# A change to a kernel

A Trainium2 kernel in raw Bass. Each change is traced through the code before it is run; then its result is given, and at the end why.

## The inputs

From the reference program:

~~~python
D_MODEL = 2048
BATCH = 1
SEQ = 512
DEPTH = 1
HEAD_DIM = 128
HEADS_PER_GROUP = 4
ATTN_GROUPS = ((128, 1), (512, 4), (2048, 16))
N_ATTN_HEADS = HEADS_PER_GROUP * len(ATTN_GROUPS)
ATTN_OUT_WIDTH = HEADS_PER_GROUP * HEAD_DIM
HQ = N_ATTN_HEADS * HEAD_DIM
SSM_WIDTH = D_MODEL // 2
SSM_GROUP = 16
SSM_GROUPS = SSM_WIDTH // SSM_GROUP
SSM_STATE = 64
D_FF = -(-8 * D_MODEL // (3 * 256)) * 256
IN_SIZES = (HQ, HQ, HQ, SSM_WIDTH, D_MODEL, D_MODEL)
IN_WIDTH = sum(IN_SIZES)
IN_SPLITS = tuple(int(i) for i in np.cumsum(IN_SIZES)[:-1])
EPS = 1e-6
DT_MIN = 1e-3
DT_MAX = 1e-1
kernel_name = 'hybrid_dilated_attn_s5_gated'
_drawn_inputs = setup_inputs
def setup_inputs(seed: int = 0) -> dict:
    key = jax.random.key(seed)
    ks = jax.random.split(key, 24)
    def nrm(k, shape, scale):
        return jax.random.normal(k, shape, jnp.float32) * scale
    def gain(k, n):
        return 1.0 + 0.02 * jax.random.normal(k, (DEPTH, n), jnp.float32)
    g, p, c = SSM_GROUPS, SSM_STATE, SSM_GROUP
    return {
        'x': nrm(ks[0], (BATCH, SEQ, D_MODEL), 1.0),
        'norm_mix_pre': gain(ks[1], D_MODEL),
        'w_in': nrm(ks[2], (DEPTH, D_MODEL, IN_WIDTH), D_MODEL ** -0.5),
        'w_attn_up': nrm(ks[3], (DEPTH, ATTN_OUT_WIDTH, D_MODEL), ATTN_OUT_WIDTH ** -0.5),
        'ssm_a_re': -0.5 + 0.01 * jax.random.normal(ks[4], (DEPTH, g, p), jnp.float32),
        'ssm_a_im': jnp.pi * jnp.arange(p, dtype=jnp.float32)[None, None, :] + 0.01 * jax.random.normal(ks[5], (DEPTH, g, p), jnp.float32),
        'ssm_log_dt': jax.random.uniform(ks[6], (DEPTH, g), jnp.float32, math.log(DT_MIN), math.log(DT_MAX)),
        'ssm_b_re': nrm(ks[7], (DEPTH, g, p, c), (2 * c) ** -0.5),
        'ssm_b_im': nrm(ks[8], (DEPTH, g, p, c), (2 * c) ** -0.5),
        'ssm_c_re': nrm(ks[9], (DEPTH, g, c, p), (2 * p) ** -0.5 * 4.0),
        'ssm_c_im': nrm(ks[10], (DEPTH, g, c, p), (2 * p) ** -0.5 * 4.0),
        'ssm_d': nrm(ks[11], (DEPTH, SSM_WIDTH), 1.0),
        'w_glu_v': nrm(ks[12], (DEPTH, SSM_WIDTH, D_MODEL), SSM_WIDTH ** -0.5),
        'w_glu_g': nrm(ks[13], (DEPTH, SSM_WIDTH, D_MODEL), SSM_WIDTH ** -0.5),
        'w_out': nrm(ks[14], (DEPTH, D_MODEL, D_MODEL), D_MODEL ** -0.5),
        'norm_mix_post': gain(ks[15], D_MODEL),
        'norm_ffn_pre': gain(ks[16], D_MODEL),
        'w_ffn_gate': nrm(ks[17], (DEPTH, D_MODEL, D_FF), D_MODEL ** -0.5),
        'w_ffn_up': nrm(ks[18], (DEPTH, D_MODEL, D_FF), D_MODEL ** -0.5),
        'w_ffn_down': nrm(ks[19], (DEPTH, D_FF, D_MODEL), D_FF ** -0.5),
        'norm_ffn_post': gain(ks[20], D_MODEL),
    }
def setup_inputs(seed=0):
    import zlib
    import numpy as np
    out = dict(_drawn_inputs(seed))
    spreads = {}
    factors = {'ssm_a_re': 8.0, 'norm_mix_post': 3.352, 'norm_ffn_pre': 3.499, 'norm_ffn_post': 4.975}
    for name, (base, spread) in spreads.items():
        noise = np.random.default_rng([zlib.crc32(name.encode()), seed]).standard_normal(out[name].shape)
        drawn = base * np.exp(spread * noise) if base else spread * noise
        out[name] = __import__('jax').numpy.asarray(drawn.astype(out[name].dtype))
    for name, factor in factors.items():
        out[name] = (out[name] * factor).astype(out[name].dtype)
    return out
~~~

## The kernel

This version passes the check below. Parts that the changes do not touch are left out, as marked.

~~~python
from contextlib import ExitStack
import math
import concourse.bass as bass
from concourse import mybir
F32 = mybir.dt.float32
F32R = mybir.dt.float32r
ALU = mybir.AluOpType
ACT = mybir.ActivationFunctionType
AX = mybir.AxisListType.X
P = 128
SEQ = 512
D = 2048
CLS = SEQ // P
KT = D // P
# ... lines 15 to 24 left out
NST = 64
# ... lines 26 to 34 left out
GS_COL = GA_COL + D
# ... lines 36 to 64 left out
def build(nc, A, out):
    ctx = ExitStack()
    with ctx:
        def sem(name):
            return ctx.enter_context(nc.semaphore(name))
# ... lines 70 to 83 left out
        stat = at_kb("stat", 98.75, [P, 3, CLS])
        smx = at_kb("smx", 98.875, [P, 3, 5])
        gain_rows = at_kb("gain_rows", 99, [2 * KT, P])
        sq_part = at_kb("sq_part", 99, [P, 4, CLS])
        x_tok = at_kb("x_tok", 100, [P, CLS, D])
        x_sq = at_kb("x_sq", 132, [P, D])
# ... lines 90 to 120 left out
        t_q = [at_kb(f"t_q{q}", kb, [P, 16, P]) for q, kb in enumerate((177, 116, 100, 108))]
        h_r = [at_kb(f"h_r{s}", kb, [P, OG, 2, P]) for s, kb in enumerate((185, 124, 128))]
        y_tok = [at_kb(f"y_tok{q}", kb, [P, L, P]) for q, kb in enumerate((140, 177, 181, 120))]
# ... lines 124 to 130 left out
        o_t = at_kb("o_t", 132, [P, CLS, D])
        x2 = at_kb("x2", 164, [P, CLS, D])
        gain_b = at_kb("gain_b", 196, [P, D])
# ... lines 134 to 144 left out
        f_t = at_kb("f_t", 188, [P, 2, 2, SEQ])
        p1_s = at_kb("p1_s", 204, [P, 2 * P])
        u2_s = at_kb("u2_s", 205, [P, 2 * P])
        q_s = at_kb("q_s", 206, [P, 2 * P])
        f_raw = at_kb("f_raw", 196, [P, 4, SEQ])
        f_hi = [at_kb(f"f_hi{i}", kb, [P, SEQ], F32R) for i, kb in enumerate((180, 188))]
        f_lo = [at_kb(f"f_lo{i}", kb, [P, SEQ], F32R) for i, kb in enumerate((182, 190))]
        e_hi = at_kb("e_hi", 132, [P, 4, 1024], F32R)
        e_lo = at_kb("e_lo", 148, [P, 4, 1024], F32R)
        ef_hi = at_kb("ef_hi", 164, [P, 4, SEQ], F32R)
        ef_lo = at_kb("ef_lo", 172, [P, 4, SEQ], F32R)
        o_gain = at_kb("o_gain", 0, [P, CLS, D])
        x2_b = at_kb("x2_b", 32, [P, CLS, D])
        o_sq = at_kb("o_sq", 100, [P, 4, SEQ])
        gain_o = at_kb("gain_o", 108, [P, D])
        gs_both = [at_kb(f"gs_both{i}", kb, [P, KT // 2, 2, 2 * P], F32R) for i, kb in enumerate((100, 116, 144))]
        gs_hi, gs_lo = ([t[:, :, i, :] for t in gs_both] for i in range(2))
        gs_tmp = [at_kb(f"gs_tmp{i}", kb, [P, KT // 4, 2 * P]) for i, kb in enumerate((177, 181, 185, 132))]
        mix_raw_b = at_kb("mix_raw_b", 191.75, [P, 4, 1024])
        mix_hi_b = at_kb("mix_hi_b", 161, [P, 2, 1024], F32R)
        mix_lo_b = at_kb("mix_lo_b", 169, [P, 2, 1024], F32R)
        mix_t_sum = at_kb("mix_t_sum", 177, [P, KT // 2, P])
        sg = [at_kb(f"sg{i}", kb, [P, 2, SEQ]) for i, kb in enumerate((181, 185))]
        mix_p1 = at_kb("mix_p1", 189, [P, 2 * P])
        mix_u2 = at_kb("mix_u2", 190, [P, 2 * P])
        mix_q = at_kb("mix_q", 140, [P, 2 * P])
        au_c = at_kb("au_c", 132, [P, 2, SEQ])
        gl_c = at_kb("gl_c", 136, [P, 2, SEQ])
# ... lines 173 to 178 stand in the diff
                         sums_both):
                self.first, self.g0, self.slot0, self.used, self.used_b = first, g0, slot0, used, used_b
                self.raws, self.hi, self.lo, self.t_sum, self.p1, self.u2, self.q = raws, hi, lo, t_sum, p1, u2, q
                self.x_hi, self.x_lo = ([x[:, k1, quad[0]], *sums, x[:, k1, quad[1]], x[:, k2, quad[0]],
                                         x[:, k2, quad[1]]] for x, sums in ((a_hi, sums_hi), (a_lo, sums_lo)))
                self.x_both = {1: [sums_both[0][:, k] for k in range(KT // 2)],
                               3: [sums_both[2][:, k] for k in range(KT // 2)],
                               6: [a_both[:, :, KT // 2 + k, quad[1]] for k in range(KT // 2)]}
                self.x_both[2] = [sums_both[1][:, k] for k in range(KT // 2)]
                self.x_both[4] = [a_both[:, :, k, quad[1]] for k in range(KT // 2)]
                if g0:
                    self.x_both[0] = [a_both[:, :, k, quad[0]] for k in range(KT // 2)]
                    self.x_both[5] = [a_both[:, :, KT // 2 + k, quad[0]] for k in range(KT // 2)]
            def at(self, g, j):
                return 4 * g + (self.first + j - 4 * self.g0)
            def times7(self, g, j):
                return 28 * g + 7 * (self.first + j - 4 * self.g0)
            def slot(self, j, p):
                return (7 * j + p + self.slot0) % 4
            def blocks(self, j):
                r = self.raws[j % 2][:, :, :].rearrange("p s (k f n) -> p (s k) f n", f=2, n=P)
                return {(kh, f): r[:, 8 * kh:8 * kh + 8, f, :] for kh in range(2) for f in range(2)}
        def two(t):
            return [t[:, i, :] for i in range(2)]
        MIX = Units(0, 0, 0, B_WO // 4 + V_EXTRA, 0, (raw, mix_raw_b), two(w_hi) + two(mix_hi_b), two(w_lo) + two(mix_lo_b),
                    mix_t_sum, mix_p1, mix_u2, mix_q, [t[:, :, :] for t in gs_hi], [t[:, :, :] for t in gs_lo],
                    [t[:, :, :, :].rearrange("p k a n -> p k (a n)") for t in gs_both])
        FFN = Units(MIX_UNITS, 1, 2, (B_FF + 16) // 4 + V_EXTRA + MIX_UNITS // 2, MIX_UNITS // 2, (raw, raw_b),
                    two(w_hi) + two(w_hi_b), two(w_lo) + two(w_lo_b), t_sum, p1_s, u2_s, q_s,
                    [s_hi[:, i] for i in (2, 0, 1)], [s_lo[:, i] for i in (2, 0, 1)],
                    [s_both[:, i].rearrange("p k a n -> p k (a n)") for i in (2, 0, 1)])
        ps = ctx.enter_context(nc.psum_tensor("ps", [P, 8, 512], F32))
        def pair(p):
            return ps[:, 2 * p:2 * p + 2, :].rearrange("p b n -> p (b n)")
        u_d = nc.dram_tensor("u_d", [L, SSM, NCH], F32, kind="Internal").ap()
        g_d = nc.dram_tensor("g_d", [OCT, P, OG * 2 * P], F32, kind="Internal").ap()
        h_d = nc.dram_tensor("h_d", [OCT, P, OG * 2, (L + 1) * CH], F32, kind="Internal").ap()
        au_d = nc.dram_tensor("au_d", [P, KT, SEQ], F32, kind="Internal").ap()
        gl_d = nc.dram_tensor("gl_d", [P, KT, SEQ], F32, kind="Internal").ap()
        m_d = nc.dram_tensor("m_d", [P, KT, SEQ], F32, kind="Internal").ap()
        x2_d = nc.dram_tensor("x2_d", [P, CLS * D], F32, kind="Internal").ap()
        f_d = nc.dram_tensor("f_d", [DKT, P, SEQ], F32, kind="Internal").ap()
        k_d = nc.dram_tensor("k_d", [SSM, KPAD], F32, kind="Internal").ap()
        landed = [sem(f"landed{s}") for s in range(4)]
        hi_ready = sem("hi_ready")
        lo_ready = sem("lo_ready")
        piece_done = sem("piece_done")
        x_in = [sem(f"x_in{c}") for c in range(CLS)]
        par_in = sem("par_in")
        c_in = sem("c_in")
        gain_in = sem("gain_in")
        b_in = sem("b_in")
        dp_in = sem("dp_in")
        skip_in = sem("skip_in")
        mix_sq = sem("mix_sq")
        ffn_sq = sem("ffn_sq")
        const = sem("const")
        pool_step = sem("pool_step")
        dve_step = sem("dve_step")
        warm = sem("warm")
        gain_tr = sem("gain_tr")
        gain_ready = sem("gain_ready")
        par_tr = sem("par_tr")
        par_banks = sem("par_banks")
        par_act = sem("par_act")
        par_dve = sem("par_dve")
        sq_done = sem("sq_done")
        rstd_in = sem("rstd_in")
        rstd_sqrt = sem("rstd_sqrt")
        scaled = sem("scaled")
        turned = sem("turned")
        turned_hi = sem("turned_hi")
        turned_lo = sem("turned_lo")
        u_copied = sem("u_copied")
        u_stored = [sem(f"u_stored{s}") for s in range(2)]
        tab_ready = sem("tab_ready")
        h_stored = sem("h_stored")
        zero_stored = sem("zero_stored")
        k_bank = sem("k_bank")
# ... lines 258 to 369 left out
        def split_hi(act, m, quads):
# ... lines 371 to 373 left out
            elif m in (B_WO + 30, B_WO + 31) or (m in (B_U + 4, B_U + 5) and quads == 0):
                act.wait_ge(piece_done, m - 3)
            elif m >= 2:
# ... lines 377 to 386 left out
        def piece_f(pe, m, quads, banks, x_hi, x_lo, kt0, first, last, halfway=None, halves=False):
# ... lines 388 to 390 left out
            for k in range(4):
                for f in range(2):
                    cols = slice(f * P, f * P + P)
# ... lines 394 to 403 left out
        def piece_f_half(pe, m, h, wh, wl, kt0, first, halfway=None):
# ... lines 405 to 407 left out
            toks = slice(2 * P * h, 2 * P * h + 2 * P)
            for k in range(4):
                for f in range(2):
                    cols = slice(f * P, f * P + P)
# ... lines 412 to 443 left out
        def last_mix_pieces(pe):
            for c in range(CLS):
                toks = slice(c * P, c * P + P)
                o = ps[:, c, :]
                for i in range(4):
# ... lines 449 to 452 left out
                    for k in range(2):
                        kt = 8 + 2 * i + k
                        nc.tensor.matmul(o, a_hi[:, kt, toks], wh[:, k, :], start=False, stop=False)
                        nc.tensor.matmul(o, a_hi[:, kt, toks], wl[:, k, :], start=False, stop=False)
                        mm = nc.tensor.matmul(o, a_lo[:, kt, toks], wh[:, k, :], start=False, stop=i == 3 and k == 1)
# ... lines 458 to 461 left out
        def piece_v(pe, m, quads, banks, kt0, first, last):
# ... lines 463 to 465 left out
            for k in range(4):
                for c in range(CLS):
                    o = ps[:, 2 * banks + c // 2, 256 * (c % 2):256 * (c % 2) + 256]
                    toks = slice(c * P, c * P + P)
# ... lines 470 to 476 left out
        def piece_v_wide(pe, m, k2, first, last):
# ... lines 478 to 480 left out
            for k in range(2):
                for c in range(CLS):
                    o = ps[:, 4 + c, :]
                    toks = slice(c * P, c * P + P)
# ... lines 485 to 488 left out
        def piece_t(pe, m, quads, bank0, x_hi, x_lo, kt0, first, last, before=None, done=None):
# ... lines 490 to 492 left out
            for c in range(CLS):
                if before:
                    before(c)
                toks = slice(c * P, c * P + P)
# ... lines 497 to 505 left out
        def load_f(sp, n, groups, kt):
# ... lines 507 to 509 left out
            sp.dma_start(f_raw[:, n % 4, :], f_d[bass.ds(kt, 1)].rearrange("k p n -> p (k n)")).then_inc(f_in[n % 4], 16)
# ... lines 511 to 571 left out
        def unit_zw(j, half):
            b = 4 * ((j + 1) % 2)
            return ps[:, b + 2:b + 4, quad[half]]
# ... lines 575 to 636 left out
        def piece_d(pe, n, groups, first, last, bank_free=None):
# ... lines 638 to 642 left out
            for c in (2, 3, 0, 1) if n == 0 else range(CLS):
                toks = slice(c * P, c * P + P)
# ... lines 645 to 650 left out
                    mm = nc.tensor.matmul(o, f_lo[n % 2][:, toks], wh[:, d, :], start=False, stop=last)
                    if last and (c < CLS - 1 or d == 0):
                        mm.then_inc(down, 1)
            mm.then_inc(piece_done, 1)
        def end_pieces(pe, n):
            for c in range(CLS):
                toks = slice(c * P, c * P + P)
                for d in range(2):
                    o = ps[:, 2 * c + d, :]
                    for i in range(4):
                        if c == 0 and d == 0:
                            pe.wait_ge(lo_ready, B_DN + n + i + 1)
                            pe.wait_ge(f_lo_ready, F0 + n + i + 1)
                        wh = e_hi[:, i, :].rearrange("p (d n) -> p d n", n=512)[:, d, :]
                        wl = e_lo[:, i, :].rearrange("p (d n) -> p d n", n=512)[:, d, :]
                        nc.tensor.matmul(o, ef_hi[:, i, toks], wh, start=False, stop=False)
                        nc.tensor.matmul(o, ef_hi[:, i, toks], wl, start=False, stop=False)
                        mm = nc.tensor.matmul(o, ef_lo[:, i, toks], wh, start=False, stop=i == 3)
                    mm.then_inc(down, 1)
        def w_tiles(w, row_tiles, rows0, cols0, n):
            return w[bass.ds(rows0, row_tiles * P), bass.ds(cols0, n)].rearrange("(k p) n -> p k n", p=P)
        w_in, w_up = A["w_in"][0], A["w_attn_up"][0]
        w_gv, w_gg, w_out = A["w_glu_v"][0], A["w_glu_g"][0], A["w_out"][0]
        w_fg, w_fu, w_fd = A["w_ffn_gate"][0], A["w_ffn_up"][0], A["w_ffn_down"][0]
        x_cls = A["x"][0].rearrange("(j c) d -> c j d", c=CLS)
        out_cls = out[0].rearrange("(j c) d -> c j d", c=CLS)
        block = ctx.enter_context(nc.Block())
        @block.sync
# ... lines 679 to 685 stand in the diff
            for gh in range(2):
                sp.dma_start(a_raw[:, 1, NST * gh:NST * gh + NST],
                             A["ssm_a_im"][0].rearrange("(q a e) p -> a q e p", q=4, a=2)[gh]).then_inc(par_in, 16)
            for ri, name in enumerate(("ssm_c_re", "ssm_c_im")):
                sp.dma_start(c_raw[:, ri, :, :, :].rearrange("p k a n -> p (k a) n"),
                              A[name][0].rearrange("(k e) c p -> (e c) k p", e=8)).then_inc(c_in, 16)
            for k in range(4, 16):
                load(sp, B_U + k, 0, w_in, 4, 4 * P * (k % 4), U_COL + 256 * (k // 4), 256)
            for pr in range(2):
                for g in range(2):
                    for k in range(8):
                        load(sp, B_QKV[pr] + 8 * g + k, 0, w_in, 4, 4 * P * (k % 4),
                             512 * g + HQ * (k // 4) + 256 * pr, 256)
                for k in range(8):
                    load_wide_v(sp, B_QKV[pr] + 16 + k, 2 * P * k, 2 * HQ + 256 * pr)
                for k in range(12):
                    load(sp, B_QKV[pr] + 24 + k, 0, w_in, 4, 4 * P * (k % 4),
                         512 * 2 + HQ * (k // 4) + 256 * pr, 256)
            for k in range(8):
                load(sp, B_G0 + k, 0, w_in, 4, 4 * P * (k % 4), (GA_COL, GS_COL)[k // 4], 256)
            for k in range(8):
                load(sp, B_AU + k, 0, w_up, 4, 0, 256 * k, 256)
            for it in range(8):
                for k in range(4):
                    load(sp, B_Y0 + 4 * it + k, 0, (w_gv, w_gg)[k // 2], 4, 4 * P * (k % 2), 256 * it, 256)
            with sp.Fori(0, 3) as g:
                for j in range(4):
                    load_unit(sp, MIX, g, j, w_in, 512 * g + (GA_COL, GS_COL)[j % 2] + 256 * (j // 2 + 1))
# ... lines 714 to 719 left out
            for k in range(16):
                load(sp, B_FF + k, 0, (w_fg, w_fu)[k // 4 % 2], 4, 4 * P * (k % 4), 256 * (k // 8), 256)
            with sp.Fori(1, FFG) as g:
                for j in range(4):
                    load_unit(sp, FFN, g, j, (w_fg, w_fu)[j % 2], 512 * g + 256 * (j // 2))
            for n in range(DKT):
                if n == 0:
                    sp.wait_ge(unit_lo, LO0 + 7 * UNITS - 7)
                load_f(sp, n, 0, n)
                load(sp, B_DN + n, 0, w_fd, 1, P * n, 0, 1024)
            with sp.Fori(0, FFG) as i:
                for k in range(4):
                    load_f(sp, DKT + k, i, sp.snap(4 * i + k))
                    load(sp, B_DN + DKT + k, i, w_fd, 1, 4 * P * i + P * k, 1024, 1024)
            for c in range(CLS):
                parts = 4 if c == CLS - 1 else 2
                for h in range(parts):
                    cols = slice(D // parts * h, D // parts * (h + 1))
                    sp.wait_ge(out_ready, 2 * c + h + 1)
                    sp.dma_start(out_cls[c][:, cols], x2_b[:, c, cols]).then_inc(stored, 16)
            sp.wait_ge(stored, 16 * (2 * CLS + 2))
        def turn_bank(n):
            return ps[:, 2 + n % 6, 0:2 * P]
        def pe_turn_half(pe, h, kts, chunks=(0, 1)):
            for kt in kts:
                n = KT * h + kt
                if n >= 6:
                    pe.wait_ge(turned_lo, n - 5)
# ... lines 748 to 755 stand in the diff
                    mm.then_inc(turned, 1)
        def mid_bank(n):
            return ps[:, 2 + (n + 2) % 6, 0:2 * P]
        def pe_mid_turn(pe, h, kts):
            for kt in kts:
                n = KT * h + kt
                if n == 0:
                    pe.wait_ge(o_copied, START + 3)
                if n in (4, 5):
                    pe.wait_ge(mix_gained, n - 1)
# ... lines 766 to 773 stand in the diff
        def pe_mid_piece(pe, k, h, halfway=None):
            pe.wait_ge(turned_lo, 2 * KT + KT * h + 4 * k + 4)
            piece_f_half(pe, B_FF + k, h, *kept(B_FF + k), 4 * k, k == 0 and h == 0, halfway)
        def pe_params(pe):
            pe.wait_ge(par_in, 64)
            for ri in range(2):
                nc.tensor.transpose(ps[:, 7, ri * HG:ri * HG + HG], a_raw[:, ri, :], ident[0:HG, 0:HG])
            nc.tensor.matmul(ps[:, 7, P:2 * P], hot[:, :], hot[:, :], start=True, stop=True).then_inc(par_tr, 1)
            pe.wait_ge(c_in, 32)
            for ri in range(2):
                for k in range(4):
                    mm = nc.tensor.transpose(ps[:, 4 + ri, k * P:k * P + P],
                                             c_raw[:, ri, k, :, :].rearrange("p a b -> p (a b)"), ident[:, :])
            mm.then_inc(par_tr, 1)
        def pe_lags(pe, b):
            pe.wait_ge(tab_ready, b + 1)
            if b == 0:
                pe.wait_ge(k_bank, 1)
            else:
                pe.wait_ge(g_copied, b)
            for gh in range(2):
                ph = slice(NST * gh, NST * gh + NST)
                for e in range(OG):
                    for ri in range(2):
                        mm = nc.tensor.matmul(
                            ps[32 * e:32 * e + CH, 6 + gh, 0:P],
                            b_bar[ph, ri, OG * b + e, :],
                            hc[ph, b % 4, e, ri, 0:L, :].rearrange("p k o -> p (k o)"),
                            start=ri == 0, stop=ri == 1)
# ... lines 803 to 811 left out
        def pe_tables(pe, half, k):
            if 1 <= k <= 8:
                (pe_lags, pe_inputs_turned)[(k - 1) % 2](pe, 4 * half + (k - 1) // 2)
# ... lines 815 to 839 left out
        def pe_scores(pe, pr, t):
# ... lines 841 to 846 left out
            qs = slice(c * P, c * P + P)
# ... lines 848 to 855 left out
        def pe_attention(pe, pr, next_piece=None):
            n0 = 8 * pr
            for t in range(2, 8 + 3):
# ... lines 859 to 871 left out
                if t >= 3:
# ... lines 873 to 876 left out
                    es = slice(h * P, h * P + P)
# ... lines 878 to 903 left out
        def pe_outputs(pe, b):
# ... lines 905 to 919 left out
            for e in range(OG):
                for ri in range(2):
                    for gh in range(2):
                        ph = slice(NST * gh, NST * gh + NST)
# ... lines 924 to 934 left out
        def _(pe):
# ... lines 936 to 989 left out
            for k in range(8):
# ... lines 991 to 997 left out
                elif k < 6:
# ... lines 999 to 1054 left out
            def down_bank_free(c, d):
                if c >= 2:
                    pe.wait_ge(c21_made, START + UNITS - 1)
                    pe.wait_ge(c11_read, START + UNITS - 1)
                    pe.wait_ge(zw_made, START + UNITS - 1)
                    pe.wait_ge(q_made, START + UNITS - 1)
                elif c == 0:
                    pe.wait_ge((c11_read, q_made)[d], START + UNITS)
                else:
                    pe.wait_ge((zw_made, c21_made)[d], START + UNITS)
            for h in range(2):
                for k in range(4):
                    piece_d(pe, DKT * h + k, 0, k == 0, False, None if k else
                            (lambda c, d: pe.wait_ge(out_gained, 2 * c + d + 1)) if h else down_bank_free)
                with pe.Fori(1, FFG - 1) as i:
                    for k in range(4):
                        piece_d(pe, DKT * h + k, i, False, False)
                if h == 0:
                    for k in range(4):
                        piece_d(pe, DKT - 4 + k, 0, False, k == 3)
            end_pieces(pe, 2 * DKT - 4)
        def act_turn_half(act, h, kts):
            for kt in kts:
                act.wait_ge(turned, KT * h + kt + 1)
                nc.scalar.activation(a_hi[:, kt, 2 * P * h:2 * P * h + 2 * P], turn_bank(KT * h + kt), ACT.Copy,
                                     scale=gain_t[:, 0, kt:kt + 1]).then_inc(turned_hi, 1)
        def act_mid_turn(act, h, kts):
            for kt in kts:
                act.wait_ge(turned, KT * (2 + h) + kt + 1)
# ... lines 1084 to 1094 stand in the diff
            if d == 3:
                if c < CLS - 1:
                    act.wait_ge(mixed, c + 1)
                else:
                    act.wait_ge(piece_done, B_FF)
            if n:
                act.wait_ge(mix_sq, n)
            nc.scalar.activation(sq_t[:, :], ps[:, 4 * (1 - d % 2) + c, :], ACT.Square,
                                 accum_out=sq_part[:, d, c:c + 1]).then_inc(mix_sq, 1)
        def act_x2_square(act, c):
            act.wait_ge(x2_ready, c + 1)
            nc.scalar.activation(o_t[:, c, :], x2[:, c, :], ACT.Square,
                                 accum_out=stat[:, 0, c:c + 1]).then_inc(sq_done, 1)
        def act_mid_root(act, n, c):
            act.wait_ge(rstd_in, CLS + n + 1)
            nc.scalar.activation(stat[:, 1, c:c + 1], stat[:, 1, c:c + 1], ACT.Sqrt).then_inc(rstd_sqrt, 1)
        def act_tables(act, half, k):
            if k in (3, 5, 7, 9):
                b = 4 * half + (k - 3) // 2
                act.wait_ge(g_made, b + 1)
                if b >= 1:
                    act.wait_ge(g_stored, 16 * b)
                nc.scalar.activation(g_st[:, :, :, :].rearrange("p a b n -> p (a b n)"), pair(3),
                                     ACT.Copy).then_inc(g_copied, 1)
                act.wait_ge(g_copied, b + 1)
                act.dma_start(g_d[b], g_st[:, :, :, :].rearrange("p a b n -> p (a b n)")).then_inc(g_stored, 16)
            if k == 10:
                act.wait_ge(k_copied, 4 * half + 4)
                for e in range(OG):
                    dst = bass.AP(tensor=k_d.tensor, offset=(group(4 * half, 0, e) * CH) * KPAD + (L - 1) * CH,
# ... lines 1125 to 1144 left out
        def act_exp(act, pr, t):
            act.wait_ge(negmax, 8 * pr + t + 1)
            nc.scalar.activation(sc[:, t % 3, :], sc[:, t % 3, :], ACT.Exp, bias=smx[:, t % 3, 2:3],
                                 scale=SCALE, accum_out=smx[:, t % 3, 3:4]).then_inc(exped, 1)
# ... lines 1149 to 1171 left out
        def _(act):
            for i, name in enumerate(("norm_mix_pre", "norm_ffn_pre")):
# ... lines 1174 to 1176 left out
            nc.scalar.activation(smx[:, 1, 0:1], smx[:, 0, 0:1], ACT.Sqrt)
# ... lines 1178 to 1274 left out
            def gate_sum_hi(c, i):
                act.wait_ge(gs_made, 4 * c + i + 1)
                kts = slice(4 * c, 4 * c + 4)
# ... lines 1278 to 1317 left out
            def mix_product(g, j, p, first, last):
# ... lines 1319 to 1321 left out
                elif not last:
# ... lines 1323 to 1329 left out
                if p == 4:
# ... lines 1331 to 1335 left out
                    elif not (isinstance(g, int) and g == 0):
# ... lines 1337 to 1342 left out
                if p == 6:
# ... lines 1344 to 1346 left out
                    elif not (isinstance(g, int) and g == 0):
# ... lines 1348 to 1440 left out
            def act_product(g, j, p, last):
# ... lines 1442 to 1444 left out
                elif j < 3:
                    operand_hi(act, FFN, g, j + 1, p - 4)
                elif not last:
                    operand_hi(act, FFN, g + 1, 0, p - 4)
                elif p < 6:
# ... lines 1450 to 1490 left out
            def last_square(n, c, d):
                if n >= 4:
                    act.wait_ge(ffn_sq, n - 3)
                nc.scalar.activation(o_sq[:, n % 4, :], ps[:, 2 * c + d % 2, :], ACT.Square,
                                     accum_out=sq_part[:, d, c:c + 1]).then_inc(ffn_sq, 1)
            def last_root(c):
                act.wait_ge(rstd_in, CLS + 9 + c)
                nc.scalar.activation(stat[:, 1, c:c + 1], stat[:, 1, c:c + 1], ACT.Sqrt).then_inc(rstd_sqrt, 1)
# ... lines 1499 to 1518 left out
                down_hi(act, k, 0)
            for k in range(4):
                n = 2 * DKT - 4 + k
                end_split_hi(act, k, B_DN + n)
                f_split_hi(act, n, 0, ef_hi[:, k, :])
            for c in range(CLS):
                for d in (2, 3):
                    act.wait_ge(down, 7 + 2 * c + d - 1)
                    last_square(6 + 2 * c + d, c, d)
                last_root(c)
        chain = [0]
        @block.vector
        def _(dve):
            def link(ins):
                chain[0] += 1
                ins.then_inc(dve_step, 1)
                dve.wait_ge(dve_step, chain[0])
            tt, ts, stt = nc.vector.tensor_tensor, nc.vector.tensor_scalar, nc.vector.scalar_tensor_tensor
            def dve_turn_half(h, kts):
                cols = slice(2 * P * h, 2 * P * h + 2 * P)
                for kt in kts:
                    dve.wait_ge(turned_hi, KT * h + kt + 1)
                    stt(a_lo[:, kt, cols], turn_bank(KT * h + kt), gain_t[:, 0, kt:kt + 1], a_hi[:, kt, cols].bitcast(F32),
                        ALU.mult, ALU.subtract).then_inc(turned_lo, 1)
            def dve_mid_turn(h, kts):
                cols = slice(2 * P * h, 2 * P * h + 2 * P)
                for kt in kts:
                    dve.wait_ge(turned_hi, KT * (2 + h) + kt + 1)
                    stt(a_lo[:, kt, cols], mid_bank(KT * h + kt), gain_t[:, 1, kt:kt + 1], a_hi[:, kt, cols].bitcast(F32),
# ... lines 1548 to 1557 stand in the diff
                    dve.wait_ge(k_made, b + 1)
                    if b == 4:
                        dve.wait_ge(k_stored, 16 * OG)
                    st = k_st[:, b % 4 // 2, :, b % 2, :]
                    link(nc.vector.tensor_copy(st, ps[:, 6:8, 0:P]))
                    i = 4 * (b // 2) + b % 2
                    tt(st[:, :, 0:CH], st[:, :, 0:CH], d_blk[:, i:i + 3:2, :], ALU.add).then_inc(k_copied, 1)
            def dve_qkv(pr, first=1, between=None):
                for i in range(first, 37):
                    split_lo(dve, B_QKV[pr] + i, 0)
                    if i in (9, 17, 33):
                        g = (9, 17, 33).index(i)
                        nc.vector.tensor_copy(k_t[:, g, :, :].rearrange("p h n -> p (h n)"),
                                              pair(1)).then_inc(k_act, 1)
                    if between:
                        between(i)
            def dve_scores(pr, t):
                h, c, n = t // CLS, t % CLS, 8 * pr + t
                s = t % 3
                if n == 0:
                    dve.wait_ge(h_stored, 16 * OCT)
                    dve.wait_ge(g_stored, 16 * OCT)
                dve.wait_ge(scores, n + 1)
                if t % CLS == 0:
                    dve.wait_ge(bias_ready, 2 * pr + h + 1)
                if t >= 3 or pr:
                    dve.wait_ge(probs_t, n - 2 if t >= 3 else 8 * pr)
                link(nc.vector.tensor_tensor_reduce(
                    out=sc[:, s, 0:512], in0=pair(t % 2)[:, 0:512],
                    in1=bias[:, h, 3 - c:7 - c, :].rearrange("p a b -> p (a b)"), scale=1.0, scalar=-3e38,
                    op0=ALU.add, op1=ALU.max, accum_out=smx[:, s, 0:1]))
                nc.vector.tensor_tensor_reduce(
                    out=sc[:, s, 512:768], in0=pair(t % 2)[:, 512:768],
                    in1=bias[:, h, 7:9, :].rearrange("p a b -> p (a b)"), scale=1.0, scalar=smx[:, s, 0:1],
                    op0=ALU.add, op1=ALU.max, accum_out=smx[:, s, 1:2]).then_inc(biased, 1)
                dve.wait_ge(biased, n + 1)
                ts(smx[:, s, 2:3], smx[:, s, 1:2], -SCALE, None, ALU.mult).then_inc(negmax, 1)
            def dve_norm(pr, t):
                s = t % 3
                dve.wait_ge(exped, 8 * pr + t + 1)
                link(nc.vector.reciprocal(smx[:, s, 4:5], smx[:, s, 3:4]))
                ts(sc[:, s, :], sc[:, s, :], smx[:, s, 4:5], None, ALU.mult).then_inc(normed, 1)
# ... lines 1600 to 1605 left out
            def dve_attention(pr, next_m=None):
                n0 = 8 * pr
                for t in range(2, 8 + 4):
# ... lines 1609 to 1612 left out
                    if t >= 4:
                        h, c, n = (t - 4) // CLS, (t - 4) % CLS, n0 + t - 4
                        dve.wait_ge(heads_hi, n + 1)
                        qs = slice(c * P, c * P + P)
# ... lines 1617 to 1635 left out
            nc.vector.memset(smx[:, 0, 0:1], 1.0).then_inc(warm, 1)
# ... lines 1637 to 1653 left out
            def steps_and_angles():
# ... lines 1655 to 1657 left out
                link(ts(pen[:, :], ps[:, 7, P:2 * P], -BIG, BIG, ALU.mult, ALU.add))
                tt(r(RE), r(ARE), r(DT), ALU.mult).then_inc(par_dve, 1)
                link(tt(r(TH), r(AIM), r(DT), ALU.mult))
                link(ts(r(T0), r(TH), 1.0 / TWO_PI, ROUND, ALU.mult, ALU.add))
                link(ts(r(T1), r(T0), ROUND, None, ALU.subtract))
# ... lines 1663 to 1665 left out
                link(ts(r(ANG), r(T2), 3.1415925, -3.1415925, ALU.min, ALU.max))
                link(ts(r(T3), r(ANG), -1.0, None, ALU.mult))
                link(tt(r(T3), r(T3), r(ANG), ALU.max))
                ts(r(CANG), r(T3), -1.0, math.pi / 2, ALU.mult, ALU.add).then_inc(par_dve, 1)
            def powers():
# ... lines 1671 to 1679 left out
                link(ts(r(T0), lam[:, 1, 0, :], -1.0, None, ALU.add))
# ... lines 1681 to 1688 left out
            def skips():
                dve.wait_ge(skip_in, 16 * OG)
                link(nc.vector.tensor_reduce(e16[:, :], ident[:, :].rearrange("p (j o) -> p o j", j=4)[:, 0:CH, :],
                                             AX, ALU.add))
# ... lines 1693 to 1717 left out
            def dve_outputs(b):
                dve.wait_ge(y_made, b + 1)
                for gh in range(2):
                    ph = slice(NST * gh, NST * gh + NST)
                    half = slice(NST * (b % 2), NST * (b % 2) + NST)
                    ins = nc.vector.tensor_copy(
                        y_tok[b // 2][ph, :, half].rearrange("p l (e o) -> p e l o", o=CH),
# ... lines 1725 to 1747 left out
            def gate_sums(c, step):
                t = gs_tmp
                n = 4 * c
                kts, far = slice(4 * c, 4 * c + 4), slice(8 + 4 * c, 12 + 4 * c)
# ... lines 1752 to 1835 left out
            def mix_product(g, j, p, first, last):
# ... lines 1837 to 1844 left out
                if p == 2:
# ... lines 1846 to 1848 left out
                    elif not first:
# ... lines 1850 to 1887 left out
            def out_gain(d):
# ... lines 1889 to 1891 left out
                cols = slice(512 * d, 512 * d + 512)
                b = 4 * (1 - d % 2)
                tt(o_t[:, :, cols], ps[:, b:b + 4, :], gain_b[:, cols].unsqueeze(1).broadcast_to([P, CLS, 512]),
# ... lines 1895 to 1922 left out
            mrg_split_lo(3)
            mrg_split_lo(4)
            mrg_split_lo(5)
            for k in range(3, 32):
                if k in (28, 29):
                    kept_split_lo(dve, B_WO + k)
                else:
                    split_lo(dve, B_WO + k, 0)
                if k in (9, 17, 25):
                    out_gain((k - 9) // 8)
            for m in (B_FF, B_FF + 1):
                kept_split_lo(dve, m)
            def mix_gain(c):
                dve.wait_ge(mix_sq, 12 + c + 1)
                cols = slice(3 * SEQ, 4 * SEQ)
                tt(o_t[:, c, cols], ps[:, c, :], gain_b[:, cols], ALU.mult).then_inc(mix_gained, 1)
                link(nc.vector.tensor_reduce(stat[:, 0, c:c + 1], sq_part[:, :, c], AX, ALU.add))
                ts(stat[:, 1, c:c + 1], stat[:, 0, c:c + 1], 1.0 / D, EPS, ALU.mult, ALU.add).then_inc(rstd_in, 1)
            def mix_root(n, c):
                dve.wait_ge(rstd_sqrt, CLS + n + 1)
                link(nc.vector.reciprocal(stat[:, 2, c:c + 1], stat[:, 1, c:c + 1]))
            def mix_residual(c):
                dve.wait_ge(mix_gained, c + 1)
                stt(x2[:, c, :], o_t[:, c, :], stat[:, 2, c:c + 1], x2[:, c, :], ALU.mult, ALU.add
                    ).then_inc(x2_ready, 1)
            def x2_mean(c):
                dve.wait_ge(sq_done, CLS + c + 1)
                ts(stat[:, 1, c:c + 1], stat[:, 0, c:c + 1], 1.0 / D, EPS, ALU.mult, ALU.add).then_inc(rstd_in, 1)
# ... lines 1951 to 1957 stand in the diff
            dve.wait_ge(x_again, 16)
            mix_residual(0)
            mix_gain(1)
            mix_root(1, 1)
            mix_residual(1)
            x2_mean(0)
            x2_scale(2, 0)
            mix_gain(2)
            mix_root(3, 2)
            mix_residual(2)
            x2_mean(1)
            x2_scale(4, 1)
            mix_gain(3)
            dve_mid_turn(0, range(4))
            mix_root(5, 3)
            mix_residual(3)
            dve_mid_turn(0, range(4, 8))
            x2_mean(2)
            split_lo(dve, B_FF + 2, 0)
# ... lines 1977 to 1985 stand in the diff
                tt(o_gain[:, c, cols], ps[:, 2 * c + d % 2, :], gain_o[:, cols], ALU.mult).then_inc(out_gained, 1)
            def sum_split_lo(n):
                dve.wait_ge(sum_hi, n + 1)
                if n < 3:
                    tt(s_lo[:, n], s_tmp[:, (3, 0, 2)[n]], s_hi[:, n].bitcast(F32), ALU.subtract).then_inc(sum_lo, 1)
                else:
                    tt(a_lo[:, k1, quad[1]], s_tmp[:, 1], a_hi[:, k1, quad[1]].bitcast(F32), ALU.subtract
                       ).then_inc(sum_lo, 1)
            def sums(k):
                t = [s_tmp[:, i] for i in range(4)]
                if k == 1:
                    link(tt(t[0], a_hi[:, k1, quad[1]].bitcast(F32), a_lo[:, k1, quad[1]].bitcast(F32), ALU.add))
                if k == 2:
                    link(tt(t[1], a_hi[:, k2, quad[1]].bitcast(F32), a_lo[:, k2, quad[1]].bitcast(F32), ALU.add))
                if k == 3:
                    link(tt(t[1], t[0], t[1], ALU.add))
                if k == 4:
                    link(tt(t[2], a_hi[:, k1, quad[0]].bitcast(F32), a_lo[:, k1, quad[0]].bitcast(F32), ALU.add))
                if k == 5:
                    tt(t[3], t[1], t[2], ALU.subtract).then_inc(sum_made, 1)
                    dve.wait_ge(sum_made, 1)
                if k == 6:
                    tt(t[0], t[2], t[0], ALU.subtract).then_inc(sum_made, 1)
                if k == 7:
                    sum_split_lo(0)
                if k == 9:
                    sum_split_lo(1)
                if k == 10:
# ... lines 2014 to 2129 left out
            def last_mean(c):
                dve.wait_ge(ffn_sq, 10 + 2 * c)
                link(nc.vector.tensor_reduce(stat[:, 0, c:c + 1], sq_part[:, :, c], AX, ALU.add))
                ts(stat[:, 1, c:c + 1], stat[:, 0, c:c + 1], 1.0 / D, EPS, ALU.mult, ALU.add).then_inc(rstd_in, 1)
            def finish(c, parts):
                dve.wait_ge(rstd_sqrt, CLS + 9 + c)
                link(nc.vector.reciprocal(stat[:, 2, c:c + 1], stat[:, 1, c:c + 1]))
                dve.wait_ge(out_gained, 10 + 2 * c)
                dve.wait_ge(x2_back, 16)
                for h in range(parts):
                    cols = slice(D // parts * h, D // parts * (h + 1))
                    stt(x2_b[:, c, cols], o_gain[:, c, cols], stat[:, 2, c:c + 1], x2_b[:, c, cols], ALU.mult,
# ... lines 2142 to 2172 left out
        def _(pool):
            steps = [0]
            def link(ins):
                steps[0] += 1
                ins.then_inc(pool_step, 1)
                pool.wait_ge(pool_step, steps[0])
            tt, ts = nc.gpsimd.tensor_tensor, nc.gpsimd.tensor_scalar
# ... lines 2180 to 2188 left out
            pool.wait_ge(x_in[CLS - 1], 16)
            for ri, name in enumerate(("ssm_b_re", "ssm_b_im")):
# ... lines 2191 to 2204 left out
            for ri, (s0, s1, op) in enumerate(((0, 1, ALU.subtract), (1, 0, ALU.add))):
# ... lines 2206 to 2208 left out
            def power(lo, n, src):
# ... lines 2210 to 2213 left out
                for ri, (x, y, op) in enumerate(((br, bi, ALU.subtract), (bi, br, ALU.add))):
# ... lines 2215 to 2224 left out
            ts(scan_a[:, 1, :, 0], lam[:, L, 1, :], -1.0, None, ALU.mult)
            link(nc.gpsimd.tensor_copy(scan_a[:, 1, :, 1], lam[:, L, 1, :]))
            def tables(half):
                for q in range(4):
                    b = 4 * half + q
                    g0 = OG * b
                    if half and q == 0:
# ... lines 2232 to 2234 left out
                    gs = slice(g0, g0 + OG)
                    for dst, pw, src, n, signs in ((bl, lam_r, b_bar, L, (ALU.subtract, ALU.add)),
# ... lines 2237 to 2243 left out
                        for ri, (x, y) in enumerate(((xr, xi), (xi, xr))):
# ... lines 2245 to 2261 left out
            def biases(pr):
                for h in range(2):
# ... lines 2264 to 2277 left out
                    ts(u7, u7, -slope(2 * pr + h) / SCALE, None, ALU.mult)
                    ts(bias[:, h, 7, :], bias[:, h, 7, :], -slope(HEADS + 2 * pr + h) / SCALE, None, ALU.mult)
                    ts(bias[:, h, 8, :], bias[:, h, 8, :], -slope(2 * HEADS + 2 * pr + h) / SCALE, None, ALU.mult
# ... lines 2281 to 2339 left out
            for it in range(1, 8):
                kts = slice(2 * it, 2 * it + 2)
# ... lines 2342 to 2357 left out
            pool.dma_start(x2[:, :, :], A["x"][0].rearrange("(j c) d -> j c d", c=CLS)).then_inc(x_again, 16)
            pool.wait_ge(x2_ready, CLS)
            pool.dma_start(x2_d, x2[:, :, :].rearrange("p c d -> p (c d)")).then_inc(x2_spilled, 16)
# ... lines 2361 to 2366 left out
def kernel(**inputs):
# ... lines 2368 to 2377 left out
    out = nc.dram_tensor("out_0", (1, SEQ, D), _mybir.dt.float32, kind="ExternalOutput").ap()
# ... lines 2379 to 2381 left out
~~~

## The check

Each version is built for the chip and then run in the instruction-level simulator with its race detector on. The run must end, and the outputs must be finite and agree with the reference within bounds. A version can fail by a data race, a semaphore race, a deadlock, NaN or inf, wrong values, a read of memory that it has not written, or a refusal by the build. The simulator fills memory that was never written with NaN and refuses most reads of bytes that still belong to an earlier tile.

## Change 1, to the kernel above

~~~diff
--- before.py
+++ after.py
@@ -173,6 +173,7 @@
         def by_kt(t):
             return t.rearrange("p (k n) -> p k n", n=P)
         quad = [slice(0, 2 * P), slice(2 * P, 4 * P)]
+        col_half = [slice(0, D // 2), slice(D // 2, D)]
         k1, k2 = slice(0, KT // 2), slice(KT // 2, KT)
         class Units:
             def __init__(self, first, g0, slot0, used, used_b, raws, hi, lo, t_sum, p1, u2, q, sums_hi, sums_lo,
@@ -679,7 +680,10 @@
         def _(sp):
             for what in ("x0", "x1", "w0", "w1", "x2", "w2", "x3", "w3"):
                 n = int(what[1])
-                if what[0] == "x":
+                if what == "x0":
+                    for half in col_half:
+                        sp.dma_start(x_tok[:, 0, half], x_cls[0][:, half]).then_inc(x_in[0], 16)
+                elif what[0] == "x":
                     sp.dma_start(x_tok[:, n, :], x_cls[n]).then_inc(x_in[n], 16)
                 else:
                     load(sp, B_U + n, 0, w_in, 4, 4 * P * n, U_COL, 256)
@@ -748,8 +752,8 @@
                 if n == 5:
                     pe.wait_ge(gain_ready, 1)
                 for c in (2 * h + i for i in chunks):
-                    if kt == 0:
-                        pe.wait_ge(scaled, c + 1)
+                    if kt in (0, KT // 2):
+                        pe.wait_ge(scaled, 2 * c + 1 + kt // (KT // 2))
                     mm = nc.tensor.transpose(turn_bank(n)[:, P * (c % 2):P * (c % 2) + P],
                                              x_tok[:, c, kt * P:kt * P + P], ident[:, :])
                 if 1 in chunks:
@@ -766,8 +770,8 @@
                 if n >= 6:
                     pe.wait_ge(turned_lo, 2 * KT + n - 5)
                 for c in (2 * h, 2 * h + 1):
-                    if kt == 0:
-                        pe.wait_ge(scaled, CLS + c + 1)
+                    if kt in (0, KT // 2):
+                        pe.wait_ge(scaled, 2 * (CLS + c) + 1 + kt // (KT // 2))
                     mm = nc.tensor.transpose(mid_bank(n)[:, P * (c % 2):P * (c % 2) + P],
                                              o_t[:, c, kt * P:kt * P + P], ident[:, :])
                 mm.then_inc(turned, 1)
@@ -1084,11 +1088,17 @@
                 nc.scalar.activation(a_hi[:, kt, 2 * P * h:2 * P * h + 2 * P], mid_bank(KT * h + kt), ACT.Copy,
                                      scale=gain_t[:, 1, kt:kt + 1]).then_inc(turned_hi, 1)
         def act_chunk(act, c):
-            act.wait_ge(x_in[c], 16)
-            if c:
+            if c == 0:
+                for i, half in enumerate(col_half):
+                    act.wait_ge(x_in[0], 16 * i + 16)
+                    sq = nc.scalar.activation(x_sq[:, half], x_tok[:, 0, half], ACT.Square,
+                                              accum_out=smx[:, 2, i:i + 1])
+                sq.then_inc(sq_done, 1)
+            else:
+                act.wait_ge(x_in[c], 16)
                 act.wait_ge(sq_done, c)
-            nc.scalar.activation(x_sq[:, :], x_tok[:, c, :], ACT.Square,
-                                 accum_out=stat[:, 0, c:c + 1]).then_inc(sq_done, 1)
+                nc.scalar.activation(x_sq[:, :], x_tok[:, c, :], ACT.Square,
+                                     accum_out=stat[:, 0, c:c + 1]).then_inc(sq_done, 1)
             act.wait_ge(rstd_in, c + 1)
             nc.scalar.activation(stat[:, 1, c:c + 1], stat[:, 1, c:c + 1], ACT.Sqrt).then_inc(rstd_sqrt, 1)
         def act_mix_square(act, n, d, c):
@@ -1548,10 +1558,13 @@
                         ALU.mult, ALU.subtract).then_inc(turned_lo, 1)
             def dve_chunk(c):
                 dve.wait_ge(sq_done, c + 1)
+                if c == 0:
+                    link(nc.vector.tensor_reduce(stat[:, 0, 0:1], smx[:, 2, 0:2], AX, ALU.add))
                 ts(stat[:, 1, c:c + 1], stat[:, 0, c:c + 1], 1.0 / D, EPS, ALU.mult, ALU.add).then_inc(rstd_in, 1)
                 dve.wait_ge(rstd_sqrt, c + 1)
                 link(nc.vector.reciprocal(stat[:, 2, c:c + 1], stat[:, 1, c:c + 1]))
-                ts(x_tok[:, c, :], x_tok[:, c, :], stat[:, 2, c:c + 1], None, ALU.mult).then_inc(scaled, 1)
+                for half in col_half:
+                    ts(x_tok[:, c, half], x_tok[:, c, half], stat[:, 2, c:c + 1], None, ALU.mult).then_inc(scaled, 1)
             def dve_tables(half, k):
                 if k in (2, 4, 6, 8):
                     b = 4 * half + k // 2 - 1
@@ -1951,7 +1964,8 @@
             def x2_scale(n, c):
                 mix_root(n, c)
                 dve.wait_ge(x2_ready, c + 1)
-                ts(o_t[:, c, :], x2[:, c, :], stat[:, 2, c:c + 1], None, ALU.mult).then_inc(scaled, 1)
+                for half in col_half:
+                    ts(o_t[:, c, half], x2[:, c, half], stat[:, 2, c:c + 1], None, ALU.mult).then_inc(scaled, 1)
             mix_gain(0)
             mix_root(0, 0)
             dve.wait_ge(o_copied, START + 3)
@@ -1977,9 +1991,9 @@
             x2_scale(6, 2)
             x2_mean(3)
             dve_mid_turn(0, range(8, 12))
-            x2_scale(7, 3)
             split_lo(dve, B_FF + 3, 0)
             dve_mid_turn(0, range(12, KT))
+            x2_scale(7, 3)
             dve_mid_turn(1, range(KT))
             def gained(c, d):
                 cols = slice(512 * d, 512 * d + 512)
~~~

### Trace

1. The hunks in order.
 - `col_half`: two slices, 0:1024 and 1024:2048.
 - sync block: chunk 0 of `x_tok` now loads as two DMAs, each doing `.then_inc(x_in[0], 16)`. The x1 to x3 loads stay single.
 - `pe_turn_half`: the wait at kt 0 becomes waits at kt 0 and kt 8 on `scaled`, at 2c+1 and 2c+2.
 - `pe_mid_turn`: the same, at 2(4+c)+1 and 2(4+c)+2.
 - `act_chunk`: chunk 0 is squared in two halves, with sums in `smx[:, 2, 0:2]` and one `sq_done` increment. Other chunks are unchanged.
 - `dve_chunk`: for c == 0 a linked reduce of `smx[:, 2, 0:2]` into `stat[:, 0, 0:1]`. The scale runs as two halves, each incrementing `scaled`.
 - `x2_scale`: two halves, each incrementing `scaled`.
 - DVE order: `x2_scale(7, 3)` moves behind `split_lo(dve, B_FF + 3, 0)` and `dve_mid_turn(0, range(12, KT))`.

2. `col_half`: D = 2048, so each slice has 1024 columns, and together they cover the row once. The name is set inside `build` before the engine functions are defined. No hole in coverage.

3. Shapes of the new loads. `x_tok[:, 0, half]` is 128 partitions by 1024 fp32, and `x_cls[0][:, half]` is 128 rows by 1024 columns in DRAM. Both sides have slowest dimension 128 and a contiguous last dimension. The destinations are disjoint. Legal copies.

4. Semaphore of the new loads. The two issues stand in one loop, `for half in col_half: sp.dma_start(...).then_inc(x_in[0], 16)`, and no wait lies between them. Both are in flight together. The consumer is:
 `act.wait_ge(x_in[0], 16 * i + 16)`
 with i = 0 giving 16 and i = 1 giving 32.
 Does a value of 16 mean that the first half has landed? The Trainium skill, on why a DMA increments its semaphore by 16, says that each participating SDMA engine posts its own +1 after its own data, and that the engines finish independently. With 128 partitions on both sides, k = 16, so each DMA contributes sixteen separate +1s.
 Trip i = 0: suppose engines 0 to 7 have finished both DMAs (16 increments) while engines 8 to 15 have finished none. `x_in[0]` reads 16 and the wait passes. By the descriptor swizzle, engines 8 to 15 write partitions 64 to 127, so columns 0:1024 there are not yet in `x_tok`. The Square then reads bytes that a DMA is still writing.
 Trip i = 1: 32 needs all increments of both, so that wait is sound.

5. Could the queue close this? Both DMAs are issued from sync, one after the other. The same page says completion is not FIFO per issuing engine, and that two in-flight DMAs sharing one semaphore let the wait for the first pass on the second's increments. The ring order on one SDMA engine orders its own two shares, but sixteen engines run at their own pace. No other wait in `act_chunk` precedes the first Square; the warm-up Sqrt on `smx` does not concern `x_in`. The suspicion stands: the wait at 16 can be met by different sets of increments.

6. For contrast, some of the other printed shared DMA counters. `pe.wait_ge(par_in, 64)` and `pe.wait_ge(c_in, 32)` appear with full totals: `c_in` has two DMAs of 16. `g_stored` is waited at 16·b on ACT before store b is issued, so only one store is outstanding at that wait. `stored` gets 2+2+2+4 = 10 DMAs and is waited at 16·(2·4+2) = 160, the full total. None of these takes an intermediate value with two DMAs in flight.

7. ACT halves. `x_sq[:, half]` are disjoint regions, so the two Squares need no wait between them. `sq_done` is on the second; ACT is strict FIFO per the skill, and the DVE waits for `sq_done` 1. Chunk 1 waits `sq_done` 1 before overwriting `x_sq`. `smx` is [P, 3, 5], 60 bytes at 98.875 KiB, so index 2, columns 0 and 1 are in bounds, ending before 99 KiB. The printed warm-up touches only `smx[:, 0, 0:1]` and `smx[:, 1, 0:1]`. No overlap.

8. DVE reduce. `stat[:, 0, 0:1]` is written by the linked reduce after `dve.wait_ge(sq_done, 1)`, and `link` waits for it before `ts` reads it. The total is the sum over both halves, and 1/D is still right. Sound.

9. `scaled` counts. Chunks 0 to 3 give 1..8. PE at kt 0 for c = 0 needs 1, at kt 8 needs 2; for c = 3 it needs 7 and 8. Mid: c = 0 gives 9 and 10, c = 3 gives 15 and 16, and the printed DVE order is 0, 1, 2, 3. All increments come from DVE in order. The transposes kt 0..7 read columns 0:1024 and kt 8..15 the rest, matching the halves. Whether a left-out line waits on `scaled` with the old count is not visible.

10. The move of `x2_scale(7, 3)`. The DVE now first needs `turned_hi` up to 2·16+16 = 48 from h = 0. Those transposes read c = 0 and 1 only, needing `scaled` at most 12, already made. Bank reuse waits `turned_lo`, which the DVE supplies in order. `mix_root(7, 3)` waits on `rstd_sqrt` 12, fed by `x2_mean(3)`, which still precedes it. `dve_mid_turn(1, ...)` comes after the scale of c = 3, so h = 1 finds 15 and 16. PE's calling order is left out, but the printed lines show no cycle.

11. Weighing. The one fault found is in step 4, at the very start: `x_in[0]` is incremented by two unordered DMAs and waited on at 16. It holds whenever the increments are treated as unordered, and the premature read of `x_tok` follows from it. The primary form is a wait that different increments can satisfy, so a semaphore race is expected; a data race on `x_tok[:, 0, 0:1024]` is the second reading. The rest closes on printed lines.

Verdict before the run: it fails with a semaphore race (chance of passing: 9 in 100).

### Result

The version failed with a semaphore race.

~~~text
SemaphoreRace: Activation (I-9764) waits for semaphore $107 x_in0 >= 16, which can be met by SP (I-173) (incremented it to 16) and also by SP (I-174) (incremented it to 32): on hardware the wait may pass after either.
~~~

## Trying a fix

Step 4 found this fault. Activation I-9764 is the first Square's wait, `x_in0 >= 16`; SP I-173 and I-174 are the two half loads, both incrementing it. A repair can give each in-flight load its own semaphore, keeping the halves overlapped. The other printed counters show no such intermediate wait.

~~~diff
--- before.py
+++ after.py
@@ -226,4 +226,5 @@
         piece_done = sem("piece_done")
         x_in = [sem(f"x_in{c}") for c in range(CLS)]
+        x_half = [x_in[0], sem("x_half1")]
         par_in = sem("par_in")
         c_in = sem("c_in")
@@ -682,6 +683,6 @@
                 n = int(what[1])
                 if what == "x0":
-                    for half in col_half:
-                        sp.dma_start(x_tok[:, 0, half], x_cls[0][:, half]).then_inc(x_in[0], 16)
+                    for half, half_in in zip(col_half, x_half):
+                        sp.dma_start(x_tok[:, 0, half], x_cls[0][:, half]).then_inc(half_in, 16)
                 elif what[0] == "x":
                     sp.dma_start(x_tok[:, n, :], x_cls[n]).then_inc(x_in[n], 16)
@@ -1091,5 +1092,5 @@
             if c == 0:
                 for i, half in enumerate(col_half):
-                    act.wait_ge(x_in[0], 16 * i + 16)
+                    act.wait_ge(x_half[i], 16)
                     sq = nc.scalar.activation(x_sq[:, half], x_tok[:, 0, half], ACT.Square,
                                               accum_out=smx[:, 2, i:i + 1])
~~~

Each half load now owns its counter, so a wait at 16 needs all sixteen increments of that load, and both waits stand before `sq_done` and the in-place scale. The cost is one more semaphore, whose total is not printed. A left-out wait on `scaled` with an old count, or a left-out PE order that conflicts with the moved `x2_scale(7, 3)`, could still surface. Both seem less likely than a pass. Chance of passing: 85 in 100.

The patched version passed the check.

The patch cures the fault: each half load has its own counter, and each Square awaits the full 16 on it. The run confirms that the check passes; the patched version was not run on a chip. The two loads still overlap, so only one more semaphore is spent. The move of `x2_scale(7, 3)` was not tested alone. The cause calls the other counters free of such waits, but for `par_in` that leans on left-out lines.

## Why change 1 failed

The deciding rule comes from the message: a wait for a count must not be one that increments it does not mean to count can help to meet, which is so when those are ordered neither after the wait nor after the increments that it counts. The Trainium skill's DMA page gives the same rule for the chip, so a chip could be harmed: the Square can read bytes of `x_tok[:, 0, 0:1024]` that have not landed (not run). Before the change, chunk 0 was one DMA with one wait at its full 16, which protected it.

The trace in hindsight. The verdict before the run was right, and step 4 decided it.

One clause of step 5 is too strong: ring order does not by itself order the writes of one engine's two shares, since a later data descriptor may finish before an earlier one; only the strongly ordered increment waits for the earlier writes. The conclusion of step 5 does not need that clause.

Step 6 rests partly on left-out lines: for `par_in` the printed code shows two DMAs, 32 in all, so calling 64 the full total leans on unseen increments. The totals for `c_in`, 32, and `stored`, 160, recount correctly.

The patched version leaves the halved Squares, the `scaled` counts and the move of `x2_scale(7, 3)` alone, so the pass settles the doubts left open in steps 9 and 10 for the simulator.

To carry over. When one DMA is split into several that share a semaphore, check every wait below the full total: unless the next DMA is issued only after that wait, or after the earlier DMA has landed, the wait does not say which part landed. Then give each part its own semaphore, or wait for the full total.
